# A change to a kernel

A Trainium2 kernel in raw Bass. Each change is traced through the code before it is run; then its result is given, and at the end why.

## The inputs

From the reference program:

~~~python
D_MODEL = 1024
BATCH = 1
SEQ = 1024
DEPTH = 2
GRID_W = 64
CTX_LEN = 256
N_MIXERS = 3
HEAD_DIM = 64
ROT_FREQS = HEAD_DIM // 4
ROPE_THETA = 10000.0
Q_BLOCK = 128
DIFF_HEADS = D_MODEL // (2 * HEAD_DIM)
DIFF_V_DIM = 2 * HEAD_DIM
SWA_Q_HEADS = D_MODEL // HEAD_DIM
SWA_KV_HEADS = 4
SWA_GROUP = SWA_Q_HEADS // SWA_KV_HEADS
WINDOW = 128
FOURIER_GROUPS = 4
FOURIER_GROUP_DIM = D_MODEL // FOURIER_GROUPS
N_GROUPS = 4
EXPERTS_PER_GROUP = 8
N_EXPERTS = N_GROUPS * EXPERTS_PER_GROUP
TOP_K = 2
D_EXPERT = 512
MOE_BLOCK = 128
EPS = 1e-6
NEG_INF = -1e30
kernel_name = 'hybrid_diffusion_trunk_diffattn_swa_fnet_hmoe'
_drawn_inputs = setup_inputs
def setup_inputs(seed: int = 0) -> dict:
    key = jax.random.key(seed)
    ks = iter(jax.random.split(key, 40))
    def nrm(shape, scale):
        return scale * jax.random.normal(next(ks), shape, jnp.float32)
    d = D_MODEL
    n_a = len(range(0, DEPTH, N_MIXERS))
    n_b = len(range(1, DEPTH, N_MIXERS))
    n_f = len(range(2, DEPTH, N_MIXERS))
    return {
        'x': nrm((BATCH, SEQ, d), 1.0),
        'c': nrm((BATCH, d), 1.0),
        'ctx': nrm((BATCH, CTX_LEN, d), 1.0),
        'c_ctx': nrm((d,), 1.0),
        'ada_w': nrm((DEPTH, d, 6 * d), 0.5 * d ** -0.5),
        'ada_b': nrm((DEPTH, 6 * d), 0.02),
        'norm1_g': 1.0 + nrm((DEPTH, d), 0.05),
        'norm2_g': 1.0 + nrm((DEPTH, d), 0.05),
        'a_wqkv': nrm((n_a, d, 3 * DIFF_HEADS * 2 * HEAD_DIM), d ** -0.5),
        'a_wo': nrm((n_a, DIFF_HEADS * DIFF_V_DIM, d), (DIFF_HEADS * DIFF_V_DIM) ** -0.5),
        'a_q_norm': 1.0 + nrm((n_a, HEAD_DIM), 0.05),
        'a_k_norm': 1.0 + nrm((n_a, HEAD_DIM), 0.05),
        'a_lambda_q1': nrm((n_a, HEAD_DIM), 0.1),
        'a_lambda_k1': nrm((n_a, HEAD_DIM), 0.1),
        'a_lambda_q2': nrm((n_a, HEAD_DIM), 0.1),
        'a_lambda_k2': nrm((n_a, HEAD_DIM), 0.1),
        'a_subln_g': 1.0 + nrm((n_a, DIFF_V_DIM), 0.05),
        'b_wqkv': nrm((n_b, d, (SWA_Q_HEADS + 2 * SWA_KV_HEADS) * HEAD_DIM), d ** -0.5),
        'b_wo': nrm((n_b, SWA_Q_HEADS * HEAD_DIM, d), (SWA_Q_HEADS * HEAD_DIM) ** -0.5),
        'b_q_norm': 1.0 + nrm((n_b, HEAD_DIM), 0.05),
        'b_k_norm': 1.0 + nrm((n_b, HEAD_DIM), 0.05),
        'b_sink': nrm((n_b, SWA_Q_HEADS), 0.5),
        'f_wo': nrm((n_f, d, d), d ** -0.5),
        'r_w1': nrm((DEPTH, d, N_GROUPS), d ** -0.5),
        'r_b1': nrm((DEPTH, N_GROUPS), 0.01),
        'r_w2': nrm((DEPTH, N_GROUPS, d, EXPERTS_PER_GROUP), d ** -0.5),
        'r_b2': nrm((DEPTH, N_GROUPS, EXPERTS_PER_GROUP), 0.01),
        'e_w13': nrm((DEPTH, N_EXPERTS, d, 2 * D_EXPERT), d ** -0.5),
        'e_w2': nrm((DEPTH, N_EXPERTS, D_EXPERT, d), D_EXPERT ** -0.5),
    }
def setup_inputs(seed=0):
    import zlib
    import numpy as np
    out = dict(_drawn_inputs(seed))
    spreads = {}
    factors = {'norm1_g': 4.963,
     'a_q_norm': 8.0,
     'a_k_norm': 8.0,
     'a_lambda_q1': 4.972,
     'a_lambda_q2': 8.0,
     'a_lambda_k2': 4.891,
     'a_subln_g': 3.336,
     'b_q_norm': 8.0,
     'b_k_norm': 8.0,
     'b_sink': 8.0,
     'r_b1': 8.0,
     'r_b2': 8.0}
    for name, (base, spread) in spreads.items():
        noise = np.random.default_rng([zlib.crc32(name.encode()), seed]).standard_normal(out[name].shape)
        drawn = base * np.exp(spread * noise) if base else spread * noise
        out[name] = __import__('jax').numpy.asarray(drawn.astype(out[name].dtype))
    for name, factor in factors.items():
        out[name] = (out[name] * factor).astype(out[name].dtype)
    return out
~~~

## The kernel

This version passes the check below. Parts that the changes do not touch are left out, as marked.

~~~python
import math
import concourse.bass as bass
from concourse import mybir
F32 = mybir.dt.float32
BF16 = mybir.dt.bfloat16
F32R = mybir.dt.float32r
I32 = mybir.dt.int32
ALU = mybir.AluOpType
ACT = mybir.ActivationFunctionType
AX = mybir.AxisListType.X
P = 128
D = 1024
KD = D // P
SEQ, CTX = 1024, 256
TX, TC = SEQ // P, CTX // P
TA = TX + TC
NTOK = SEQ + CTX
HALF = 512
# ... lines 19 to 59 left out
TILES = [TA, TX]
# ... lines 61 to 66 left out
def build(nc, x, c, ctx, c_ctx, ada_w, ada_b, norm1_g, norm2_g, a_wqkv, a_wo, a_q_norm, a_k_norm,
# ... lines 68 to 73 left out
    mod_d = dram("mod_d", [2, 2, 6 * D])
# ... lines 75 to 77 left out
    y_d = dram("y_d", [2 * NTOK, D])
# ... lines 79 to 104 left out
    wsel = sb("wsel", [P, 2, TA])
# ... lines 106 to 112 left out
    arena0_at = (arena0 + 63) // 64 * 64
    limit = nc.sbuf_usable_end
    class Arena:
        def __init__(self, tag, at=None):
            self.tag, self.at = tag, at or arena0_at
        def __call__(self, name, shape, dt=F32):
            size = (4 if dt != BF16 else 2) * math.prod(shape[1:])
            t = nc.alloc_sbuf_tensor_at(f"{self.tag}_{name}", shape, dt, offset=self.at)
            self.at += (size + 63) // 64 * 64
            assert self.at <= limit, (self.tag, name, self.at, limit)
            return t
    psum = nc.alloc_psum_tensor("psum", [P, 8, HALF], F32)
    def sem(name):
# ... lines 126 to 134 stand in the diff
            self.sem, self.base, self.n = sem(name), 0, 0
        def link(self, eng, ins):
            self.n += 1
            ins.then_inc(self.sem, 1)
            eng.wait_ge(self.sem, self.base + self.n)
        def trips(self, eng, n, body):
            if n == 1:
                return body(0)
            start, self.n = self.base + self.n, 0
            with eng.Fori(0, n) as i:
# ... lines 145 to 149 left out
    dvec, poolc = Chain("s_dve_chain"), Chain("s_pool_chain")
    def trips(eng, n, body, chain=None, links=0):
        if chain is None:
            if n == 1:
                return body(0)
            with eng.Fori(0, n) as i:
# ... lines 156 to 158 left out
        chain.trips(eng, n, body)
    def tile_steps(eng, tiles, step, chain=None, links=0):
# ... lines 161 to 163 left out
    def settled(eng, s, value):
        eng.wait_ge(s, value)
        if not isinstance(value, int):
            eng.sem_inc(s_settled, 1)
# ... lines 168 to 191 left out
    A = Arena("qkv", Q.at)
    qw = A("w", [P, 2, KD, HALF])
    rope = A("rope", [P, 2, 2, TA, HD])
    qsq = A("sq", [P, 2, HALF])
    qms = A("ms", [P, 2, 8])
    qrs = A("rs", [P, 2, 8])
    qxn = A("xn", [P, 2, HALF])
    qt1 = A("t1", [P, 2, HALF])
    qt2 = A("t2", [P, 2, HALF])
    qrot = A("rot", [P, 2, HALF])
    qstg = A("stg", [P, 2, 2, 4, P], F32R)
    after_qkv = A.at
    A = Arena("ada", after_qkv)
    PASS = 4 * HALF
    adaw = A("w", [P, 3, PASS])
    adab = A("b", [P, 6, HALF])
    crow = A("crow", [32, P])
    cs = A("cs", [P, 2, KD])
    A = Arena("prep1", after_qkv)
    vstg = A("vstg", [P, TA, 256])
    A = Arena("tail", arena0_at + 178304)
    pg2 = A("g2", [P, 2, D])
    pxt1 = A("x1", [P, 2, D])
    fg = nc.alloc_sbuf_tensor_at("last_g", [P, D], F32, offset=arena0_at + 178304)
    fxa = nc.alloc_sbuf_tensor_at("last_x", [P, 3, D], F32, offset=arena0_at + 178304 + 4 * D)
    A = Arena("prep")
# ... lines 218 to 220 left out
    pxt0 = nc.alloc_sbuf_tensor_at("prep_x", [P, 2, D], F32, offset=A.at)
# ... lines 222 to 234 left out
    for l, sections in enumerate([[("qk", 8, 0, TA), ("qk", 8, 0, TA), ("qk", 8, 1, TA), ("qk", 8, 1, TA), ("v", 0, 0, TA), ("v", 0, 0, TA)],
                                  [("kv", 4, 1, TA), ("qk", 8, 0, TX), ("qk", 8, 0, TX)]]):
        for chunk, (kind, heads, which, nt) in enumerate(sections):
# ... lines 238 to 245 left out
    def load_qkv(sp, l, chunk):
        C = chunk + 6 * l
        sp.wait_ge(s_qwfree, C + 1)
        sp.dma_start(qw[:, C % 2], WQKV[l].rearrange("(k p) n -> p k n", p=P)[:, :, part_of(l, chunk) * HALF:(part_of(l, chunk) + 1) * HALF]).then_inc(s_qw[C % 2], 16)
    def load_x(sp, l, t):
# ... lines 251 to 254 left out
        else:
            src = ctx[0, (t - TX) * P:(t - TX + 1) * P, :] if t >= TX else x[0, t * P:(t + 1) * P, :]
# ... lines 257 to 259 left out
    def load_y(sp, t):
        sp.dma_start(py2[:, t % 2], y_d[t * 2 * P:(t + 1) * 2 * P, :].rearrange("(p c) n -> p c n", c=2)).then_inc(s_px[t % 2], 16)
    def sp_ahead(sp, l):
        sp.wait_ge(s_fbtab, l + 1)
        if l == 0:
            for t in range(2):
                load_x(sp, 1, t)
            for s in range(2):
                sp.dma_start(pg2[:, s], mod_d[0, s:s + 1, 5 * D:].broadcast_to([P, D])).then_inc(s_pg, 16)
# ... lines 269 to 322 left out
    def pe_cond(pe, n):
# ... lines 324 to 327 left out
        for j in range(4):
            ins = nc.tensor.matmul(psum[32 * j:32 * j + 2, cond_bank(p), :], cs[:, :, k], adaw[:, n % 3, j * HALF:(j + 1) * HALF], start=(k == 0), stop=(k == KD - 1))
# ... lines 330 to 335 left out
    def pe_front(pe, l):
# ... lines 337 to 347 left out
        def product(u):
# ... lines 349 to 358 left out
            if u.n + 1 == len(units) or units[u.n + 1].chunk != u.chunk:
                pe.wait_ge(s_qacc, u.U + 1)
                pe.sem_inc(s_qwfree, 1)
# ... lines 362 to 369 left out
        if l == 0:
            pe.sem_inc(s_qwfree, 2)
# ... lines 372 to 396 left out
    def act_small_loads(act, step):
        if step == 0:
            act.dma_start(sinks[:, :], b_sink.broadcast_to([P, 16])).then_inc(s_small, 16)
            act.dma_start(subg[:, :], a_subln_g.rearrange("o e -> e o")).then_inc(s_small, 16)
            for l in range(2):
                act.dma_start(brt[:, l, 0:NG], r_b1[l:l + 1, :].broadcast_to([P, NG])).then_inc(s_small, 16)
                act.dma_start(brt[:, l, NG:], r_b2[l:l + 1].rearrange("o g e -> o (g e)").broadcast_to([P, NE])).then_inc(s_small, 16)
# ... lines 404 to 410 left out
    def act_first_loads(act):
# ... lines 412 to 414 left out
        for dst, src in vecs:
            act.dma_start(dst, src.broadcast_to([P, HD])).then_inc(s_adabias, 16)
        act.wait_ge(s_adazero, 1)
        for l in range(2):
            for j in range(4):
                act.dma_start(adab[32 * j:32 * j + 2, 3 * l:3 * l + 3], ada_b[l:l + 1, :].rearrange("o (p j n) -> j o p n", p=3, j=4)[j].broadcast_to([2, 3, HALF])).then_inc(s_adabias, 16)
    def act_put_mod(act, p):
        act.wait_ge(s_adasum, 4 * (p + 1))
        for j in range(4):
            act.dma_start(mod_d[p // 3, :, p % 3 * PASS + j * HALF:p % 3 * PASS + (j + 1) * HALF], adab[32 * j:32 * j + 2, p]).then_inc(s_adaput, 16)
    def act_front(act, l):
        units = UNIT[l]
        def weigh(t):
# ... lines 428 to 431 left out
            nc.scalar.activation(pu[:, t % 2], py2[:, t % 2, 0], ACT.Copy, scale=wsel[:, 0, t:t + 1]).then_inc(s_py0, 1)
        def square(t):
# ... lines 434 to 437 left out
            nc.scalar.activation(psq[:, t % 2], (pu if l else pxt0)[:, t % 2], ACT.Square, scale=1 / 32, accum_out=pss[:, t % 2:t % 2 + 1]).then_inc(s_pss, 1)
            if l:
                act.dma_start(xs_d[t * P:(t + 1) * P, :], pu[:, t % 2]).then_inc(s_pst[t % 2], 16)
        def put(t):
            s = int(t >= TX)
            act.wait_ge(s_ptp, TA * l + t + 1)
            for k in range(KD if l else KD // 2):
                ins = nc.scalar.activation(hT[:, k, t * P:(t + 1) * P], psum[:, 4 + 2 * (t % 2) + k // 4, (k % 4) * P:(k % 4 + 1) * P], ACT.Identity,
                                           bias=mod_b[:, l, s, k:k + 1], scale=mod_a[:, l, s, k:k + 1])
            ins.then_inc(s_pta, 1)
        def evac(u):
# ... lines 449 to 453 left out
            nc.scalar.activation(qstg[:, u.par, 0, 0:nb], psum[:, 2 + u.par, 0:nb * P].rearrange("p (b n) -> p b n", b=nb), ACT.Copy).then_inc(s_qhi, 1)
# ... lines 455 to 457 left out
        def take(u):
            act.wait_ge(s_qacc, u.U + 1)
            if u.kind == "v":
                at = (u.chunk - 4) * HALF
                nc.scalar.activation(V[:, u.t, at:at + HALF], psum[:, u.par, :], ACT.Copy).then_inc(s_qaccfree, 1)
            if u.kind == "kv":
                nc.scalar.activation(vstg[:, u.t, :], psum[:, u.par, 256:512], ACT.Copy)
            if u.heads:
                nc.scalar.activation(qsq[:, u.par, 0:u.heads * HD], psum[:, u.par, 0:u.heads * HD], ACT.Square, scale=1 / 8).then_inc(s_qsq, 1)
        if l == 0:
            act.sem_inc(s_qaccfree, 2)
            act.sem_inc(s_qst[0], 16)
            act.sem_inc(s_qst[1], 16)
# ... lines 471 to 512 left out
    def pool_rstd(pool, dst, src, half, ready, request):
        settled(pool, *request)
        poolc.link(pool, nc.gpsimd.tensor_scalar(src, src, EPS, None, ALU.add))
        nc.gpsimd.tensor_tensor(dst, src, half, ALU.pow).then_inc(ready, 1)
    def pool_front(pool, l):
# ... lines 518 to 520 left out
        def rotate(u):
# ... lines 522 to 528 left out
            for b in range(2):
                for a in range(2):
                    o = a * 32 + b * 16
                    sn = rope[:, u.which, 1, u.t, o:o + 16].unsqueeze(1).broadcast_to([P, heads, 16])
# ... lines 533 to 544 left out
    def dve_cond(dve, p):
        dve.wait_ge(s_adarow, 8 * (p + 1))
        for j in range(4):
            rows = slice(32 * j, 32 * j + 2)
            nc.vector.tensor_tensor(adab[rows, p], psum[rows, cond_bank(p), :], adab[rows, p], ALU.add).then_inc(s_adasum, 1)
    def dve_columns(dve, l):
        dve.wait_ge(s_colt, l + 1)
        cols = psum[:, 6 if l else 2, :].rearrange("p (b j r) -> p b j r", b=4, j=4)
        for s in range(2):
            nc.vector.tensor_copy(mod_b[:, l, s].rearrange("p (j b) -> p b j", b=4), cols[:, :, 0:2, s])
            ins = nc.vector.scalar_tensor_tensor(mod_a[:, l, s].rearrange("p (j b) -> p b j", b=4), cols[:, :, 2:4, s], 1.0,
                                                 normg[:, l].rearrange("p (j b) -> p b j", b=4), ALU.add, ALU.mult)
        ins.then_inc(s_cold, 1)
        dve.wait_ge(s_cold, l + 1)
    def dve_rope(dve, l):
        dvec.link(dve, nc.vector.tensor_scalar(gains[:, 2 * l], gains[:, 2 * l], SCALE, None, ALU.mult))
        for w in range(2):
            g = gains[:, 2 * l + w]
            gs = g.rearrange("p (a b f) -> p a b f", a=2, b=2)
            nc.vector.tensor_tensor(rope[:, w, 0], cst[:, C_COS:C_COS + TA * HD].rearrange("p (t d) -> p t d", d=HD),
                                    g.unsqueeze(1).broadcast_to([P, TA, HD]), ALU.mult)
            sn = cst[:, C_SIN:C_SIN + TA * HD].rearrange("p (t a b f) -> p t a b f", a=2, b=2, f=16)
            dst = rope[:, w, 1].rearrange("p t (a b f) -> p t a b f", a=2, b=2)
            for a in range(2):
                for b in range(2):
                    ins = nc.vector.tensor_tensor(dst[:, :, a, b, :], sn[:, :, a, b, :],
                                                  gs[:, a, 1 - b, :].unsqueeze(1).broadcast_to([P, TA, 16]), ALU.mult)
        ins.then_inc(s_rope, 1)
        dve.wait_ge(s_rope, l + 1)
    def dve_small(dve):
        nc.vector.tensor_copy(ident_h[:, :], ident)
        dvec.link(dve, nc.vector.memset(mask_h[:, :, :, :], 0.0))
# ... lines 577 to 580 left out
        dvec.link(dve, nc.vector.tensor_scalar(subg[:, :], subg[:, :], 1.0 - LAM_INIT, None, ALU.mult))
        dvec.link(dve, nc.vector.tensor_tensor(lamw[:, :, :], lamv[:, 0:4:2], lamv[:, 1:4:2], ALU.mult))
        nc.vector.reduce_sum(lams[:, 0:2], lamw[:, :, :], AX).then_inc(s_lam, 1)
    def dve_lambda(dve):
        dve.wait_ge(s_lam, 2)
        dvec.link(dve, nc.vector.tensor_tensor(neglam[:, :], lams[:, 3:4], lams[:, 2:3], ALU.subtract))
        dvec.link(dve, nc.vector.tensor_scalar(neglam[:, :], neglam[:, :], -LAM_INIT, None, ALU.add))
    def dve_front(dve, l):
        units = UNIT[l]
        def combine(t):
# ... lines 591 to 595 left out
            nc.vector.tensor_tensor(u, pxt1[:, t % 2], u, ALU.add).then_inc(s_pu, 1)
# ... lines 597 to 619 left out
        def rotate(u):
# ... lines 621 to 625 left out
            nc.vector.tensor_tensor(xn3, psum[:, par, 0:n].rearrange("p (h d) -> p h d", d=HD),
                                    qrs[:, par, 0:heads].unsqueeze(2).broadcast_to([P, heads, HD]), ALU.mult).then_inc(s_qxn, 1)
            dve.wait_ge(s_qxn, u.R + 1)
            dve.sem_inc(s_qaccfree, 1)
# ... lines 630 to 634 left out
            nc.vector.tensor_tensor(qrot[:, par, 0:n], qt1[:, par, 0:n], qt2[:, par, 0:n], ALU.add).then_inc(s_qrot, 1)
        if l == 0:
# ... lines 637 to 640 left out
            dve.sem_inc(s_qtr, 2)
            dve.sem_inc(s_qev, 2)
# ... lines 643 to 690 left out
    A = Arena("out", after_V)
    oT = A("oT", [P, KD, NTOK])
    A = Arena("att0", A.at)
# ... lines 694 to 698 left out
        A.at = KQ_AT + (n + 1) * 8 * D * 4
# ... lines 700 to 707 left out
    on = A("on", [P, 2, P])
# ... lines 709 to 714 left out
    A = Arena("att1")
# ... lines 716 to 718 left out
    A = Arena("att1b", KQ_AT)
# ... lines 720 to 723 left out
    def load_wo(sp, l):
        for n in range(2):
            sp.dma_start(wo[:, :, n * HALF:(n + 1) * HALF], [a_wo, b_wo][l][0, :, n * HALF:(n + 1) * HALF].rearrange("(k p) n -> p k n", p=P)).then_inc(s_pw[n], 16)
# ... lines 727 to 731 left out
    def load_head(sp, h, only=None):
# ... lines 733 to 783 left out
    def pe_att0(pe):
# ... lines 785 to 807 left out
        for n, (h, t) in enumerate(UNITS0):
# ... lines 809 to 825 left out
            if ins is None:
                pe.sem_inc(s_turn[2], 1)
# ... lines 828 to 842 left out
    def act_att0(act):
# ... lines 844 to 850 left out
        def square(n):
            act.wait_ge(s_raw, n + 1)
            nc.scalar.activation(osq[:, n % 2], raw[:, n % 2], ACT.Square, scale=P ** -0.5, accum_out=ssq[:, n % 2]).then_inc(s_sumsq, 1)
# ... lines 854 to 858 left out
        for n, (h, t) in enumerate(UNITS0):
# ... lines 860 to 865 left out
            nc.scalar.activation(aT0[:, n % 2, 0:nb, :], psum[:, 6, 0:nb * P].rearrange("p (b n) -> p b n", n=P), ACT.Copy).then_inc(s_took[0], 1)
# ... lines 867 to 873 left out
            if ins is None:
                act.sem_inc(s_took[2], 1)
# ... lines 876 to 881 left out
    def dve_att0(dve):
# ... lines 883 to 888 left out
        def weigh(n):
# ... lines 890 to 895 left out
            nc.vector.scalar_tensor_tensor(prob0[:, 2 * q, 0:width], prob0[:, 2 * q + 1, 0:width], coef[:, q], prob0[:, 2 * q, 0:width], ALU.mult, ALU.add).then_inc(s_mix, 1)
# ... lines 897 to 917 left out
    def pe_att1(pe):
# ... lines 919 to 949 left out
        for n, (t, j) in enumerate(UNITS1):
# ... lines 951 to 963 left out
            else:
                pe.sem_inc(s_turn[2], 1)
# ... lines 966 to 974 left out
    def act_att1(act):
# ... lines 976 to 991 left out
        for n, (t, j) in enumerate(UNITS1):
            act.wait_ge(s_turn[0], N0 + n + 1)
            nc.scalar.activation(aT1[:, n % 2, 0:4, :], psum[:, 6, :].rearrange("p (b n) -> p b n", n=P), ACT.Copy).then_inc(s_took[0], 1)
# ... lines 995 to 997 left out
            if total > 8:
                nc.scalar.activation(aT1[:, n % 2, 8:total, :], psum[:, 6, 0:(total - 8) * P].rearrange("p (b n) -> p b n", n=P), ACT.Copy).then_inc(s_took[2], 1)
            else:
                act.sem_inc(s_took[2], 1)
            expo(n + 2, 0)
    def dve_att1(dve):
        NU = len(UNITS1)
        def peak(n, m):
# ... lines 1006 to 1010 left out
            dvec.link(dve, nc.vector.reduce_max(mx[:, n % 2, m:m + 1], psum[:, 3 * m:3 * m + 3, :].rearrange("p b n -> p (b n)")[:, 0:width], AX, negate=True))
            nc.vector.tensor_tensor(nmax[:, n % 2, m:m + 1], mx[:, n % 2, m:m + 1], negsink[:, h:h + 1], ALU.min).then_inc(s_nmax, 1)
        def weigh(n):
# ... lines 1014 to 1017 left out
            dvec.link(dve, nc.vector.tensor_tensor(rden[:, q], den[:, q], es[:, q], ALU.add))
# ... lines 1019 to 1052 left out
    A = Arena("post")
# ... lines 1054 to 1056 left out
    A = Arena("postb", KQ_AT)
# ... lines 1058 to 1062 left out
    R = Arena("route", arena0_at + 178304)
# ... lines 1064 to 1079 left out
    A = Arena("postc", KQ_AT + 16 * D * 4)
# ... lines 1081 to 1083 left out
    def sp_post(sp, l):
        def step(t, par):
# ... lines 1086 to 1088 left out
            else:
                src = ctx[0, (t - TX) * P:(t - TX + 1) * P, :] if isinstance(t, int) and t >= TX else x[0, ds(t * P, P), :]
            sp.wait_ge(s_pinfree, T + 1)
            sp.dma_start(xt[:, par], src).then_inc(s_pin[par], 16)
            if isinstance(t, int) and t < 2 - l:
                for n, src in enumerate([mod_d[l, t:t + 1, 2 * D:3 * D], mod_d[l, t:t + 1, 3 * D:4 * D],
                                         mod_d[l, t:t + 1, 4 * D:5 * D], norm2_g[l:l + 1, :]]):
                    sp.dma_start(bc[:, t, n], src.broadcast_to([P, D])).then_inc(s_bc[t], 16)
# ... lines 1097 to 1099 left out
    def pe_post(pe, l):
# ... lines 1101 to 1114 left out
        def step(t, par):
# ... lines 1116 to 1118 left out
            for n in range(2):
                if first:
                    pe.wait_ge(s_pw[n], 16 * (l + 1))
                for k in range(KD):
                    ins = nc.tensor.matmul(psum[:, 2 * par + n, :], oT[:, k, t * P:(t + 1) * P], wo[:, k, n * HALF:(n + 1) * HALF], start=(k == 0), stop=(k == KD - 1))
# ... lines 1124 to 1128 left out
        if l == 0:
            pe.sem_inc(s_pinfree, 2)
# ... lines 1131 to 1135 left out
    def dve_pick(dve, l, t):
        V_ = nc.vector
        L = lambda ins: dvec.link(dve, ins)
# ... lines 1139 to 1147 left out
        L(V_.tensor_scalar(gone[:, :], gone[:, :], BIG, -BIG, ALU.mult, ALU.add))
        L(V_.tensor_tensor(egated[:, :].rearrange("p (g e) -> p g e", g=NG), logits[:, t, NG:].rearrange("p (g e) -> p g e", g=NG),
                           gone[:, :].unsqueeze(2).broadcast_to([P, NG, EPG]), ALU.add))
        first_of(egated[:, :], NE, ecode[:, :], tops[:, 1:2], chosen[:, 0, t])
        L(V_.scalar_tensor_tensor(egated[:, :], chosen[:, 0, t], -2 * BIG, egated[:, :], ALU.mult, ALU.add))
        first_of(egated[:, :], NE, ecode[:, :], tops[:, 2:3], chosen[:, 1, t])
        V_.tensor_tensor(edist[:, t:t + 1], tops[:, 2:3], tops[:, 1:2], ALU.subtract)
        L(V_.tensor_tensor(both[:, t], chosen[:, 0, t], chosen[:, 1, t], ALU.add))
        total = pre[:, t + 1] if t + 1 < TILES[l] else tot[:, :]
        return V_.tensor_tensor(total, pre[:, t], both[:, t], ALU.add)
    def dve_post(dve, l):
        for n in range(2):
            nc.vector.tensor_copy(rowmap[:, n], col(3 + 2 * l + n).broadcast_to([P, P]))
        nc.vector.tensor_copy(expmap[:, :], col(0).broadcast_to([P, P]))
        dvec.link(dve, nc.vector.memset(pre[:, 0], 0.0))
        if l == 0:
            dve.sem_inc(s_x1, 2)
            dve.sem_inc(s_rld, 2)
            dve.sem_inc(s_h2td, 1)
# ... lines 1167 to 1169 left out
        def logit(t, par):
            T = TA * l + t
            dve.wait_ge(s_rl, T + 1)
            nc.vector.tensor_tensor(logits[:, ds(t, 1), :].rearrange("p o n -> p (o n)"), psum[:, 6 + par, 0:NG + NE], brt[:, l, :], ALU.add).then_inc(s_rld, 1)
        def step(t, par):
            T = TA * l + t
            s = int(isinstance(t, int) and t >= TX)
            begin = isinstance(t, int) and t in (0, TX)
            if begin:
                dve.wait_ge(s_bc[s], 64 * (1 + l))
                nc.vector.scalar_tensor_tensor(bc[:, s, 2], bc[:, s, 2], 1.0, bc[:, s, 3], ALU.add, ALU.mult).then_inc(s_bcd, 1)
# ... lines 1181 to 1184 left out
            dvec.link(dve, nc.vector.tensor_tensor(x1[:, par], y, bc[:, s, 0], ALU.mult))
            dvec.link(dve, nc.vector.tensor_tensor(x1[:, par], x1[:, par], xt[:, par], ALU.add))
            dve.sem_inc(s_x1, 1)
            dve.sem_inc(s_pinfree, 1)
# ... lines 1189 to 1195 left out
            if later:
                logit(t - 1, 1 - par)
                dve.wait_ge(s_rld, 2 + T)
                dvec.link(dve, dve_pick(dve, l, t - 1))
        tile_steps(dve, TILES[l], step, dvec, 2)
# ... lines 1201 to 1204 left out
    def act_post(act, l):
        if l == 0:
            for s in s_x1st + s_h2st:
                act.sem_inc(s, 16)
            act.sem_inc(s_h2ta, 1)
        def lower(t, par):
            T = TA * l + t
            act.wait_ge(s_h2t, T + 1)
            nc.scalar.activation(h2T[:, par, 0:4, :], psum[:, 4, :].rearrange("p (b n) -> p b n", b=4), ACT.Copy).then_inc(s_h2ta, 1)
            act.dma_start(h2_d[ds(t * P, P), :], h2[:, par]).then_inc(s_h2st[par], 16)
        def step(t, par):
            T = TA * l + t
            act.wait_ge(s_x1, T + 3)
            nc.scalar.activation(xsq[:, par], x1[:, par], ACT.Square, scale=1 / 32, accum_out=xss[:, par:par + 1]).then_inc(s_x1ss, 1)
# ... lines 1219 to 1223 left out
        for s in s_x1st + s_h2st:
            act.wait_ge(s, 16 + 16 * (TA // 2 if l == 0 else (TA + TX) // 2))
    def pool_post(pool, l):
        def step(t, par):
            T = TA * l + t
            s = int(isinstance(t, int) and t >= TX)
# ... lines 1230 to 1232 left out
            nc.gpsimd.tensor_tensor(h2[:, par], hm[:, par], bc[:, s, 1], ALU.add).then_inc(s_h2, 1)
# ... lines 1234 to 1238 left out
    M = Arena("moe")
# ... lines 1240 to 1246 left out
    yo = M("yo", [P, 2, D])
    yof = M("yof", [P, D])
# ... lines 1249 to 1251 left out
    A = Arena("route1", M_X)
# ... lines 1253 to 1277 left out
    def dve_route(dve, l):
        nt, fb0 = TILES[l], NU[l]
        V_ = nc.vector
        L = lambda ins: dvec.link(dve, ins)
# ... lines 1282 to 1293 left out
        dve.sem_inc(s_exptab, 1)
        dve.wait_ge(s_rtm, 5 * l + 4)
        every = lambda row: row.unsqueeze(1).broadcast_to([P, nt, NE])
# ... lines 1297 to 1302 left out
        L(V_.tensor_scalar(fbn[:, 0], fbn[:, 0], 0.0, float(P - 1), ALU.max, ALU.add))
# ... lines 1304 to 1306 left out
        L(V_.tensor_tensor_scan(cum[:, :], ones[:, 0:NE], fbn[:, 0], 0.0, ALU.mult, ALU.add))
        V_.tensor_scalar(blkcount[:, l:l + 1], cum[:, NE - 1:NE], 1.0, None, ALU.add)
        L(V_.tensor_tensor(delta[:, :], cum[:, :], fbn[:, 0], ALU.subtract))
        L(V_.tensor_scalar(delta[:, :], delta[:, :], float(P), float(P * (fb0 + 1)), ALU.mult, ALU.add))
# ... lines 1311 to 1313 left out
        L(V_.tensor_tensor(p3, rank, b3, ALU.add))
# ... lines 1315 to 1323 left out
        V_.scalar_tensor_tensor(lane[:, :, 0:nt], blkf[:, :, 0:nt], -float(P), slot[:, :, 0:nt], ALU.mult, ALU.add)
        for q in range(2):
            ins = V_.tensor_tensor(onblk[:, q, 0:nt], iota[:, 0:NBT].unsqueeze(1).broadcast_to([P, nt, NBT]),
                                   blkf[:, q, 0:nt].unsqueeze(2).broadcast_to([P, nt, NBT]), ALU.is_equal)
            ins.then_inc(s_rt, 1)
        dve.wait_ge(s_rt, 2 * (l + 1))
        for q in range(2):
            V_.tensor_tensor(value[:, q, 0:nt, 1], onblk[:, q, 0:nt], cst[:, C_TOK:C_TOK + nt].unsqueeze(2).broadcast_to([P, nt, NBT]), ALU.mult)
            V_.tensor_tensor(onlane[:, q, 0:nt], iota.unsqueeze(1).broadcast_to([P, nt, P]),
                             lane[:, q, 0:nt].unsqueeze(2).broadcast_to([P, nt, P]), ALU.is_equal).then_inc(s_rtp, 1)
        dve.wait_ge(s_rtm, 5 * l + 5)
        V_.tensor_scalar(table[:, 1], psum[:, 2, NBT:2 * NBT], 0.0, float(EMPTY), ALU.is_equal, ALU.mult)
        L(V_.tensor_scalar(table[:, 0], psum[:, 2, NBT:2 * NBT], 256.0, -256.0, ALU.mult, ALU.add))
        L(V_.tensor_tensor(table[:, 0], psum[:, 2, 0:NBT], table[:, 0], ALU.add))
        L(V_.tensor_tensor(table[:, 0], table[:, 0], table[:, 1], ALU.add))
        L(V_.tensor_copy(rowtab[:, :], table[:, 0]))
        L(V_.tensor_scalar(toktab[:, :], rowtab[:, :], 1, None, ALU.arith_shift_right))
    def dve_shares(dve, l):
        nt = TILES[l]
        V_ = nc.vector
        L = lambda ins: dvec.link(dve, ins)
# ... lines 1345 to 1348 left out
        L(V_.tensor_scalar(u(2), eexp[:, 0:nt], 1.0, None, ALU.add))
        L(V_.reciprocal(u(0), u(2)))
        L(V_.tensor_tensor(wsel[:, 0, 0:nt], u(1), u(0), ALU.mult))
        L(V_.tensor_tensor(wsel[:, 1, 0:nt], eexp[:, 0:nt], wsel[:, 0, 0:nt], ALU.mult))
    def dve_fallback_table(dve, l):
        V_ = nc.vector
        L = lambda ins: dvec.link(dve, ins)
        L(V_.tensor_tensor(cmp_[:, :, :], cum[:, :].unsqueeze(1).broadcast_to([P, NFB, NE]),
                           iota[:, 0:NFB].unsqueeze(2).broadcast_to([P, NFB, NE]), ALU.is_le))
# ... lines 1358 to 1360 left out
        dve.sem_inc(s_fbtab, 1)
    def act_route(act, l):
# ... lines 1363 to 1367 left out
        for q in range(2):
            ins = nc.scalar.activation(value[:, q, 0:nt, 0], onblk[:, q, 0:nt], ACT.Copy, scale=col(1 + q))
# ... lines 1370 to 1376 left out
    def pe_route(pe, l):
# ... lines 1378 to 1390 left out
        nc.tensor.matmul(rank, rowmap[small, 0], byrank[small].unsqueeze(1).broadcast_to([NE, nt, NE]), start=False, stop=True)
# ... lines 1392 to 1402 left out
    s_used = sem("s_used")
    s_xg = [sem("s_xg0"), sem("s_xg1")]
    s_ys = [sem("s_ys0"), sem("s_ys1")]
    s_xt, s_xta, s_xtd, s_gate, s_sil, s_hh, s_ht, s_hte, s_y0, s_ya, s_yd, s_xz = [
        sem(n) for n in ("s_xt", "s_xta", "s_xtd", "s_gate", "s_sil", "s_hh", "s_ht", "s_hte", "s_y0", "s_ya", "s_yd", "s_xz")]
    UBASE = [0, NU[0]]
    def chunk_plan():
        plan, chunk, ready, done = [], [{}, {}], {}, {}
        steps, count = [0, 0], 0
        for l in range(2):
            for i in range(NU[l] + 1):
                new = []
                parts = {"half0": (i, 0), "up": (i, 1), "down": (i - 1, 2)}
# ... lines 1416 to 1431 left out
    def sp_moe_loads(sp, l, first, last):
# ... lines 1433 to 1435 left out
        for pl, i, new in PLAN:
            for n, r, piece in new:
# ... lines 1438 to 1440 left out
                    experts[r] = sp.value_load(exptab[0:1, r:r + 1], min_val=0, max_val=NE - 1)
                if n >= RING:
                    sp.wait_ge(s_used, FREED[n - RING])
                e = experts[r]
                src = w2v[:, ds(e, 1), :, :] if piece == 2 else w13v[:, ds(e, 1), 4 * piece:4 * piece + 4, :]
                sp.dma_start(ring[:, n % RING].rearrange("p k f -> p (k f)"), src.rearrange("p o k f -> p (o k f)")).then_inc(s_ring[n % RING], 16)
    def sp_moe_first(sp, l):
        sp.wait_ge(s_exptab, l + 1)
# ... lines 1449 to 1454 stand in the diff
        nu, base, xbase = NU[l], UBASE[l], UBASE[l] + l
        def gather(i):
            if i > nu:
                return
            if i >= 2:
                pool.wait_ge(s_xt, 2 * (xbase + i - 1))
            pool.indirect_dma_start(xg[:, i % 2], None, h2_d, bass.IndirectOffsetOnAxis(toktab[:, i:i + 1], 0),
                                    bounds_check=NTOK - 1, oob_is_err=False).then_inc(s_xg[i % 2], 16)
        def scatter(i):
            pool.wait_ge(s_ya, base + i + 1)
            pool.wait_ge(s_yd, base + i + 1)
            pool.indirect_dma_start(y_d, bass.IndirectOffsetOnAxis(rowtab[:, i:i + 1], 0), yo[:, i % 2], None,
# ... lines 1467 to 1481 left out
    def pe_moe(pe, l):
# ... lines 1483 to 1499 left out
        def gate_up(i):
            pe.wait_ge(s_xta, xbase + i + 1)
            pe.wait_ge(s_xtd, xbase + i + 1)
            for half in range(2):
# ... lines 1504 to 1511 left out
                ins.then_inc(s_used, 1)
        def down(i):
            pe.wait_ge(s_hte, base + i + 1)
            if base + i:
                pe.wait_ge(s_ya, base + i)
                pe.wait_ge(s_yd, base + i)
            arrived(i, 2)
            for h in range(2):
                for k in range(4):
                    for r, part in columns(i):
                        ins = nc.tensor.matmul(psum[part, 5 + h, :], hT2[:, k, part], ring[:, CHUNK[l][r, 2] % RING, k, h * HALF:(h + 1) * HALF],
                                               start=(k == 0), stop=(k == 3))
                ins.then_inc(s_used if h else s_y0, 1)
# ... lines 1525 to 1531 left out
        for i in range(nu + 1):
# ... lines 1533 to 1535 left out
            if i:
                down(i - 1)
# ... lines 1538 to 1540 left out
    def used_by(l, i, what):
        return READY[l, i, what]
    def act_moe(act, l):
        nu, base, xbase = NU[l], UBASE[l], UBASE[l] + l
        def take_x(i):
            act.wait_ge(s_xt, 2 * (xbase + i) + 1)
            nc.scalar.activation(xT[:, 0:4, :], psum[:, 2, :].rearrange("p (b n) -> p b n", b=4), ACT.Copy).then_inc(s_xta, 1)
# ... lines 1548 to 1550 left out
                act.wait_ge(s_hh, base + i)
            nc.scalar.activation(sg[:, :], psum[:, 0, :], ACT.Silu).then_inc(s_sil, 1)
        def take_y(i):
            act.wait_ge(s_used, used_by(l, i, "down"))
            if ys_need(l, i):
                act.wait_ge(s_ys[i % 2], ys_need(l, i))
            nc.scalar.activation(yo[:, i % 2, HALF:], psum[:, 6, :], ACT.Copy).then_inc(s_ya, 1)
        take_x(0)
        for i in range(nu + 1):
# ... lines 1560 to 1566 stand in the diff
        before = (NU[0] + 1 - i % 2) // 2 * l + i // 2
        return 16 * before + 16 * (i % 2 == 0) if before else 0
    def dve_moe(dve, l):
        nu, base, xbase = NU[l], UBASE[l], UBASE[l] + l
        def take_x(i):
            dve.wait_ge(s_xt, 2 * (xbase + i) + 2)
            nc.vector.tensor_copy(xT[:, 4:8, :], psum[:, 3, :].rearrange("p (b n) -> p b n", b=4)).then_inc(s_xtd, 1)
        def multiply(i):
            dve.wait_ge(s_sil, base + i + 1)
            dve.wait_ge(s_used, used_by(l, i, "up"))
            nc.vector.tensor_tensor(hh[:, :], psum[:, 1, :], sg[:, :], ALU.mult).then_inc(s_hh, 1)
        def take_h(i):
            dve.wait_ge(s_ht, base + i + 1)
            nc.vector.tensor_copy(hT2[:, :, :], psum[:, 4, :].rearrange("p (b n) -> p b n", b=4)).then_inc(s_hte, 1)
        def take_y(i):
# ... lines 1582 to 1588 stand in the diff
        for i in range(nu + 1):
            if i < nu:
                multiply(i)
                take_x(i + 1)
            if i:
                take_y(i - 1)
            if i < nu:
# ... lines 1596 to 1602 stand in the diff
        n = eng.snap(n, min_val=1, max_val=NFB + 1)
        before = counts.get((eng, 0), 0)
        counts[eng, l] = n
        with eng.Fori(0, n) as b:
            body(b, before + b)
    def fallback_slot(l, part):
        return (CHUNKS[l] + part) % RING
    def sp_fallback(sp, l):
# ... lines 1611 to 1613 left out
        sp.wait_ge(s_used, max(FREED[CHUNKS[l] + part - RING] for part in range(3)))
        if l == 0:
            sp.sem_inc(s_ope, 4)
        def body(b, B):
# ... lines 1618 to 1622 left out
            sp.dma_start(ring[:, fallback_slot(l, 2)].rearrange("p k f -> p (k f)"),
                         w2v[:, ds(e, 1), :, :].rearrange("p o k f -> p (o k f)")).then_inc(s_ow2, 16)
        fallback_loop(sp, l, body)
    def pool_fallback(pool, l):
        par = NU[l] % 2
        pool.wait_ge(s_xt, 2 * (UBASE[l] + NU[l] + l + 1))
        def body(b, B):
# ... lines 1630 to 1635 left out
            settled(pool, s_oea, 3 * B + 6)
            settled(pool, s_oed, 4 * B + 8)
            pool.indirect_dma_start(y_d, bass.IndirectOffsetOnAxis(sidx[:, :], 0), yof[:, :], None,
# ... lines 1639 to 1641 left out
    def pe_fallback(pe, l):
# ... lines 1643 to 1646 left out
        def body(b, B):
            pe.wait_ge(s_oea, 3 * B + 3)
            pe.wait_ge(s_oed, 4 * B + 4)
# ... lines 1650 to 1661 left out
            pe.wait_ge(s_oed, 4 * B + 5)
# ... lines 1663 to 1666 left out
            pe.wait_ge(s_oed, 4 * B + 7)
            pe.wait_ge(s_ow2, 16 * B + 16)
            pe.wait_ge(s_ya, base + nu)
            pe.wait_ge(s_yd, base + nu)
            for h in range(2):
                for k in range(4):
                    ins = nc.tensor.matmul(psum[:, 5 + h, :], hT2[:, k, :], ring[:, fallback_slot(l, 2), k, h * HALF:(h + 1) * HALF], start=(k == 0), stop=(k == 3))
            ins.then_inc(s_ope, 1)
        fallback_loop(pe, l, body)
    def act_fallback(act, l):
        if l == 0:
            act.sem_inc(s_oea, 3)
        def body(b, B):
            act.wait_ge(s_ope, 4 * B + 5)
            nc.scalar.activation(sg[:, :], psum[:, 0, :], ACT.Silu).then_inc(s_oea, 1)
# ... lines 1682 to 1688 stand in the diff
            dve.sem_inc(s_oed, 4)
        def body(b, B):
            dve.wait_ge(s_oea, 3 * B + 4)
            nc.vector.tensor_tensor(hh[:, :], psum[:, 1, :], sg[:, :], ALU.mult).then_inc(s_oed, 1)
            dve.wait_ge(s_ope, 4 * B + 6)
            nc.vector.tensor_copy(xT[:, 4:8, :], psum[:, 3, :].rearrange("p (b n) -> p b n", b=4)).then_inc(s_oed, 1)
# ... lines 1695 to 1708 stand in the diff
        return fxa[:, t] if t < 3 else fxb[:, t - 3]
# ... lines 1710 to 1757 stand in the diff
            for l in range(2):
                for part in (sp_front, sp_att, sp_post):
                    part(sp, l)
                    phase_end(sp)
                sp_moe_first(sp, l)
                phase_end(sp)
                sp_moe(sp, l)
                sp_ahead(sp, l)
                phase_end(sp)
            sp_last(sp)
        @block.gpsimd
        def _(pool):
            for l in range(2):
                for part in (pool_front, pool_att, pool_post):
                    part(pool, l)
                    phase_end(pool)
# ... lines 1774 to 1781 stand in the diff
                for part in (pe_front, pe_att, pe_post, pe_route, pe_moe):
                    part(pe, l)
                    phase_end(pe)
        @block.vector
        def _(dve):
            for l in range(2):
                for part in (dve_front, dve_att, dve_post, dve_route, dve_moe):
                    part(dve, l)
                    phase_end(dve)
            dve_last(dve)
        @block.scalar
        def _(act):
            for l in range(2):
                for part in (act_front, act_att, act_post, act_route, act_moe):
                    part(act, l)
                    phase_end(act)
# ... lines 1798 to 1848 left out
~~~

## The check

Each version is built for the chip and then run in the instruction-level simulator with its race detector on. The run must end, and the outputs must be finite and agree with the reference within bounds. A version can fail by a data race, a semaphore race, a deadlock, NaN or inf, wrong values, a read of memory that it has not written, or a refusal by the build. The simulator fills memory that was never written with NaN and refuses most reads of bytes that still belong to an earlier tile.

## Change 1, to the kernel above

~~~diff
--- before.py
+++ after.py
@@ -126,9 +126,12 @@
         return nc.alloc_semaphore(name)
     s_phase = sem("s_phase")
     phases = {}
-    def phase_end(eng):
+    def phase_end(eng, drain=True):
         phases[eng] = phases.get(eng, 0) + 1
-        eng.drain().then_inc(s_phase, 1)
+        if drain:
+            eng.drain().then_inc(s_phase, 1)
+        else:
+            eng.sem_inc(s_phase, 1)
         eng.wait_ge(s_phase, 5 * phases[eng])
     class Chain:
         def __init__(self, name):
@@ -1449,6 +1452,8 @@
         sp_moe_loads(sp, l, 0, HEAD)
     def sp_moe(sp, l):
         sp.wait_ge(s_xg[0], xg_count(l, 0))
+        if l:
+            sp.dma_start(fg[:, :], mod_d[1, 0:1, 5 * D:].broadcast_to([P, D])).then_inc(s_fg, 16)
         sp_moe_loads(sp, l, HEAD, 10 ** 6)
         sp_fallback(sp, l)
     def pool_moe(pool, l):
@@ -1560,7 +1565,7 @@
             if i < nu:
                 silu(i)
                 take_x(i + 1)
-            if i:
+            if i and l == 0:
                 take_y(i - 1)
         act_fallback(act, l)
     def ys_need(l, i):
@@ -1582,7 +1587,13 @@
             dve.wait_ge(s_y0, base + i + 1)
             if ys_need(l, i):
                 dve.wait_ge(s_ys[i % 2], ys_need(l, i))
-            nc.vector.tensor_copy(yo[:, i % 2, 0:HALF], psum[:, 5, :]).then_inc(s_yd, 1)
+            if l == 0:
+                nc.vector.tensor_copy(yo[:, i % 2, 0:HALF], psum[:, 5, :]).then_inc(s_yd, 1)
+            else:
+                dve.wait_ge(s_fg, 16)
+                nc.vector.tensor_tensor(yo[:, i % 2, 0:HALF], psum[:, 5, :], fg[:, 0:HALF], ALU.mult).then_inc(s_yd, 1)
+                dve.wait_ge(s_used, used_by(l, i, "down"))
+                nc.vector.tensor_tensor(yo[:, i % 2, HALF:], psum[:, 6, :], fg[:, HALF:], ALU.mult).then_inc(s_ya, 1)
         take_x(0)
         dve_shares(dve, l)
         dve_fallback_table(dve, l)
@@ -1596,7 +1607,7 @@
                 take_h(i)
         dve_fallback(dve, l)
     s_ow, s_ox, s_ope, s_oea, s_oed, s_oys, s_oidx = [sem(n) for n in ("s_ow", "s_ox", "s_ope", "s_oea", "s_oed", "s_oys", "s_oidx")]
-    s_ow2 = sem("s_ow2")
+    s_ow2, s_fg = sem("s_ow2"), sem("s_fg")
     counts = {}
     def fallback_loop(eng, l, body):
         n = eng.value_load(blkcount[0:1, l:l + 1], min_val=1, max_val=NFB + 1)
@@ -1682,7 +1693,10 @@
             act.wait_ge(s_ope, 4 * B + 6)
             nc.scalar.activation(xT[:, 0:4, :], psum[:, 2, :].rearrange("p (b n) -> p b n", b=4), ACT.Copy).then_inc(s_oea, 1)
             act.wait_ge(s_ope, 4 * B + 8)
-            nc.scalar.activation(yof[:, HALF:], psum[:, 6, :], ACT.Copy).then_inc(s_oea, 1)
+            if l == 0:
+                nc.scalar.activation(yof[:, HALF:], psum[:, 6, :], ACT.Copy).then_inc(s_oea, 1)
+            else:
+                act.sem_inc(s_oea, 1)
         fallback_loop(act, l, body)
     def dve_fallback(dve, l):
         if l == 0:
@@ -1695,14 +1709,19 @@
             dve.wait_ge(s_ope, 4 * B + 7)
             nc.vector.tensor_copy(hT2[:, :, :], psum[:, 4, :].rearrange("p (b n) -> p b n", b=4)).then_inc(s_oed, 1)
             dve.wait_ge(s_ope, 4 * B + 8)
-            nc.vector.tensor_copy(yof[:, 0:HALF], psum[:, 5, :]).then_inc(s_oed, 1)
+            if l == 0:
+                nc.vector.tensor_copy(yof[:, 0:HALF], psum[:, 5, :]).then_inc(s_oed, 1)
+            else:
+                nc.vector.tensor_tensor(yof[:, :], psum[:, 5:7, :].rearrange("p b n -> p (b n)"), fg[:, :], ALU.mult).then_inc(s_oed, 1)
         fallback_loop(dve, l, body)
-    s_fin, s_fyin = [sem("s_fin0"), sem("s_fin1")], [sem(f"s_fyin{n}") for n in range(4)]
-    s_fw, s_fm, s_fx, s_fxp, s_fg = sem("s_fw"), sem("s_fm"), sem("s_fx"), sem("s_fxp"), sem("s_fg")
+    s_fin, s_fyin = [sem("s_fin0"), sem("s_fin1")], [sem(f"s_fyin{n}") for n in range(TX)]
+    s_fw, s_fm, s_fx = sem("s_fw"), sem("s_fm"), sem("s_fx")
     s_fst = sem("s_fst")
     A = Arena("last")
     fy = A("y", [P, 4, 2, D])
-    fu = A("u", [P, TX, D])
+    fu = nc.alloc_sbuf_tensor_at("last_u", [P, TX, D], F32, offset=arena0_at + 6 * 4 * D * 4)
+    fyb = nc.alloc_sbuf_tensor_at("last_yb", [P, 3, 2, D], F32, offset=arena0_at + 6 * 4 * D * 4 + 4 * TX * D)
+    at_y = lambda t: fy[:, t % 4] if t < 4 or t == 7 else fyb[:, t - 4]
     SPARE = next(n for n in range(4, RING - 1) if not {n, n + 1} & {fallback_slot(1, part) for part in range(3)})
     fxb = nc.alloc_sbuf_tensor_at("last_xb", [P, 5, D], F32, offset=arena0_at + SPARE * 4 * D * 4)
     def last_x(t):
@@ -1710,48 +1729,35 @@
     def last_ahead(sp):
         for t in range(3):
             sp.dma_start(fxa[:, t], xs_d[t * P:(t + 1) * P, :]).then_inc(s_fin[0], 16)
-        sp.dma_start(fg[:, :], mod_d[1, 0:1, 5 * D:].broadcast_to([P, D])).then_inc(s_fg, 16)
         sp.wait_ge(s_used, used_by(1, len(UNITS[1]) - 1, "down"))
         for t in range(3, TX):
             sp.dma_start(fxb[:, t - 3], xs_d[t * P:(t + 1) * P, :]).then_inc(s_fin[1], 16)
     def sp_last(sp):
         for t in range(TX):
-            if t >= 4:
-                sp.wait_ge(s_fm, t - 3)
-            sp.dma_start(fy[:, t % 4], y_d[t * 2 * P:(t + 1) * 2 * P, :].rearrange("(p c) n -> p c n", c=2)).then_inc(s_fyin[t % 4], 16)
+            if t == 7:
+                sp.wait_ge(s_fm, 4)
+            sp.dma_start(at_y(t), y_d[t * 2 * P:(t + 1) * 2 * P, :].rearrange("(p c) n -> p c n", c=2)).then_inc(s_fyin[t], 16)
     def act_last(act):
         for t in range(TX):
-            act.wait_ge(s_fyin[t % 4], 16 * (t // 4 + 1))
-            nc.scalar.activation(fu[:, t], fy[:, t % 4, 0], ACT.Copy, scale=wsel[:, 0, t:t + 1]).then_inc(s_fw, 1)
+            act.wait_ge(s_fyin[t], 16)
+            nc.scalar.activation(fu[:, t], at_y(t)[:, 0], ACT.Copy, scale=wsel[:, 0, t:t + 1]).then_inc(s_fw, 1)
             if t >= 2:
                 store_out(act, t - 2)
         store_out(act, TX - 2)
         store_out(act, TX - 1)
         act.wait_ge(s_fst, 16 * TX)
     def store_out(act, t):
-        if t % 2:
-            act.wait_ge(s_fx, t // 2 + 1)
-        else:
-            act.wait_ge(s_fxp, t // 2 + 1)
+        act.wait_ge(s_fx, t + 1)
         act.dma_start(out[0, t * P:(t + 1) * P, :], fu[:, t]).then_inc(s_fst, 16)
     def dve_last(dve):
-        dve.wait_ge(s_fg, 16)
+        dve.wait_ge(s_fin[0], 48)
+        dve.wait_ge(s_fin[1], 80)
         for t in range(TX):
             dve.wait_ge(s_fw, t + 1)
             u = fu[:, t]
-            dvec.link(dve, nc.vector.scalar_tensor_tensor(u, fy[:, t % 4, 1], wsel[:, 1, t:t + 1], u, ALU.mult, ALU.add))
-            nc.vector.tensor_tensor(u, u, fg[:, :], ALU.mult).then_inc(s_fm, 1)
-            if t % 2:
-                dve.wait_ge(s_fm, t + 1)
-                dve.wait_ge(s_fin[0], 48)
-                dve.wait_ge(s_fin[1], 80)
-                nc.vector.tensor_tensor(u, last_x(t), u, ALU.add).then_inc(s_fx, 1)
-    def pool_last(pool):
-        pool.wait_ge(s_fin[0], 48)
-        pool.wait_ge(s_fin[1], 80)
-        for t in range(0, TX, 2):
-            pool.wait_ge(s_fm, t + 1)
-            nc.gpsimd.tensor_tensor(fu[:, t], last_x(t), fu[:, t], ALU.add).then_inc(s_fxp, 1)
+            nc.vector.scalar_tensor_tensor(u, at_y(t)[:, 1], wsel[:, 1, t:t + 1], u, ALU.mult, ALU.add).then_inc(s_fm, 1)
+            dve.wait_ge(s_fm, t + 1)
+            nc.vector.tensor_tensor(u, last_x(t), u, ALU.add).then_inc(s_fx, 1)
     with nc.Block() as block:
         @block.sync
         def _(sp):
@@ -1774,8 +1780,7 @@
                 pool_route(pool, l)
                 phase_end(pool)
                 pool_moe(pool, l)
-                phase_end(pool)
-            pool_last(pool)
+                phase_end(pool, False)
         @block.tensor
         def _(pe):
             for l in range(2):
~~~

### Trace

1. Hunks in order.
 - `phase_end(eng, drain=True)`: a False form increments `s_phase` with `sem_inc` in place of a drain.
 - `sp_moe`, l = 1: DMA of `mod_d[1, 0:1, 5*D:]` into `fg`, `s_fg` += 16, after the `s_xg[0]` wait.
 - `act_moe`: `take_y` only for l = 0.
 - `dve_moe.take_y`, l = 1: two multiplies by `fg` halves, banks 5 and 6, incrementing `s_yd` and `s_ya`.
 - `s_fg` is allocated earlier.
 - `act_fallback`, l = 1: a bare `s_oea` increment. `dve_fallback`, l = 1: the whole `yof` from banks 5 and 6 times `fg`.
 - Last stage: eight `s_fyin`, `fu` moved, new `fyb` and `at_y`, the `fg` load leaves `last_ahead`, the pool tail is removed, DVE does every add.
 - Pool's phase end after `pool_moe` passes False, in both layers.

2. Arithmetic. The old result was x + g·(w0·y0 + w1·y1). The new one stores g·y in `y_d` and forms w0·(g·y0) + w1·(g·y1) + x. Layer 1 has TX tiles only, so row 0 of `mod_d[1]` is the right gate for every token. Layer 0 still stores raw y, and its `weigh`/`combine` lines are unchanged. The values agree apart from rounding.

3. Operands. `tensor_tensor(yo[...], psum[:, 5, :], fg[:, 0:HALF])` has one PSUM and one SBUF input, which the Trainium skill's PSUM page allows (at most one tensor input from PSUM). `psum[:, 5:7, :]` flattened is 1024 contiguous fp32; `peak` already reads three banks that way with `reduce_max`. The shapes are [P, 1024] on all sides, so the build has nothing here to refuse.

4. Can `take_y` deadlock? For i = 0 at l = 1: DVE runs `multiply(0)`, `take_x(1)`, `take_h(0)`. At the next trip it runs `multiply(1)`, `take_x(2)`, then `take_y(0)`: `s_y0` >= base+1, `s_ys[0]` >= `ys_need(1, 0)`, `s_fg` >= 16, then `s_used` at "down" of block 0. PE's `down(0)` needs `s_hte`, `s_ya`/`s_yd` at base and a ring chunk; between h = 0 and h = 1 it has no wait. So the `s_used` wait is met without any further DVE step. `down(1)` waits for `s_ya` and `s_yd` at base+1, both now from DVE. A middle trip is the same shifted by one, and the last trip i = nu runs only `take_y(nu-1)`.

5. Is `s_ya` met by mixed increments? Layer 0's come from ACT and precede the phase barrier; layer 1's come from DVE. The totals stay base+i+1. Banks 5 and 6 are read after `s_y0` and "down", and rewritten after both counts. `yo` reuse is guarded by `ys_need` ahead of both writes.

6. Does ACT lose a needed wait? `silu` keeps its `s_hh` wait, and `take_x(i+1)` waits for a PE transpose count. `sg` and `xT` reuse did not rest on the `take_y` lines. Settled.

7. Fallback at l = 1. ACT waits `s_ope` >= 4B+8 and then increments from the sequencer, which does not mean its `xT` copy has finished. Could that release someone early? The consumers printed are 3B+3 on PE and 3B+6 on Pool, each needing all the increments of a trip, and 3B+4 on DVE, which silu must supply before PE can reach 4B+8. So the early increment cannot replace a missing one. DVE's `yof` write keeps the chain that the first half had.

8. The undrained Pool phase end. Without the drain, the scatter counts must be waited elsewhere, in lines 1467 to 1481 and 1639 to 1641, left out. Pool's index tile `sidx` is consumed by a scatter, so its producers must be waited before that. The printed lines show no Pool compute left open, and the count stays 5 per phase. Nothing shown fails.

9. Last stage. `fy` fills 0 to 32768 from the arena start. `fu` fills 98304 to 131072, `fyb` 131072 to 155648, below 178304. `fxb` starts at SPARE·16384 with 20480 bytes. With SPARE = 4 it ends at 86016 and is clear; with SPARE = 5 it would end at 102400 and touch `fu`. RING and CHUNKS are left out, so this stays unsettled. Tile 7 reuses `fy[:, 3]`; `s_fm` >= 4 covers tile 3's DVE read, and that read followed ACT's through `s_fw`. Tiles 4 to 6 use `fyb[0..2]`, each once. DVE waits for both `s_fin` counts before any add, then `s_fm` before its own in-place read. `store_out` waits `s_fx` >= t+1. This part is ordered.

10. `fg`'s bytes: `offset=arena0_at + 178304`, 4096 bytes. `R = Arena("route", arena0_at + 178304)` starts at the same byte, as does `pg2`. Who is still using route tiles when the DMA goes out? Layer 1's SP passes the route phase end, waits for `s_xg[0]`, and issues it. That gather needs only `toktab`. DVE at that time is at `take_x(0)`, which needs PE transposes of the gathered block, and only afterwards runs `dve_shares` (reads `eexp`, writes `u(..)`) and `dve_fallback_table` (reads `cum`, writes `cmp_`), ending with `dve.sem_inc(s_fbtab, 1)`.

11. Is there another order? The loads into this range in `sp_ahead` sit behind its `sp.wait_ge(s_fbtab, l + 1)`: `pg2` in layer 0 is one. That wait is the line that says DVE has left the route tiles. In `sp_moe` the new DMA comes before it, and `dve.wait_ge(s_fg, 16)` is placed only in `take_y`, after both DVE helpers. So nothing orders the DMA against those reads and writes, in either direction.

12. Do the live tiles lie in the first 4096 bytes of R? Lines 1064 to 1079 are left out. `eexp`, `cum` and `cmp_` must survive the gathers, and the other route arena, `route1`, starts at `M_X`, inside the moe arena, so R is their natural home. Their offsets in it are not shown. If the first 4 KiB hold only `chosen` or other dead pick tiles, the load is harmless.

13. Weighing. Steps 2 to 8 close, and step 9 rests on an unseen SPARE. The riskiest access is the early `fg` load over the start of the route arena without the `s_fbtab` wait. If a live tile shares those bytes, the detector should report a DMA write unordered with DVE, on every schedule. The forecast is a data race, with a pass close behind, since the tile offsets are unseen.

Verdict before the run: it fails with a data race (chance of passing: 47 in 100).

### Result

The version passed the check. It also gave the right result on a Trainium2 chip.

## Why change 1 passed

A near version failed with a semaphore race:

~~~text
SemaphoreRace: Activation (I-25355) waits for semaphore $238 s_fyin1 >= 16, which can be met by SP (I-2665) (incremented it to 16) and also by SP (I-2670) (incremented it to 32): on hardware the wait may pass after either.
~~~

From that version to this one:

~~~diff
--- before.py
+++ after.py
@@ -1715,5 +1715,5 @@
                 nc.vector.tensor_tensor(yof[:, :], psum[:, 5:7, :].rearrange("p b n -> p (b n)"), fg[:, :], ALU.mult).then_inc(s_oed, 1)
         fallback_loop(dve, l, body)
-    s_fin, s_fyin = [sem("s_fin0"), sem("s_fin1")], [sem(f"s_fyin{n}") for n in range(4)]
+    s_fin, s_fyin = [sem("s_fin0"), sem("s_fin1")], [sem(f"s_fyin{n}") for n in range(TX)]
     s_fw, s_fm, s_fx = sem("s_fw"), sem("s_fm"), sem("s_fx")
     s_fst = sem("s_fst")
@@ -1737,10 +1737,8 @@
             if t == 7:
                 sp.wait_ge(s_fm, 4)
-            sp.dma_start(at_y(t), y_d[t * 2 * P:(t + 1) * 2 * P, :].rearrange("(p c) n -> p c n", c=2)).then_inc(s_fyin[t % 4], 16)
-            if t == 3:
-                sp.wait_ge(s_fyin[0], 16)
+            sp.dma_start(at_y(t), y_d[t * 2 * P:(t + 1) * 2 * P, :].rearrange("(p c) n -> p c n", c=2)).then_inc(s_fyin[t], 16)
     def act_last(act):
         for t in range(TX):
-            act.wait_ge(s_fyin[t % 4], 16 * (t // 4 + 1))
+            act.wait_ge(s_fyin[t], 16)
             nc.scalar.activation(fu[:, t], at_y(t)[:, 0], ACT.Copy, scale=wsel[:, 0, t:t + 1]).then_inc(s_fw, 1)
             if t >= 2:
~~~

The riskiest place is the last stage's `y_d` loads. The kernel before the change let tiles t and t + 4 share a semaphore, but `sp.wait_ge(s_fm, t - 3)` stood before each load from tile 4 on. DVE increments `s_fm` only after ACT has passed its wait and weighed the earlier tile, so the two increments were never in flight together. The new `fyb` buffers remove that wait for tiles 4 to 6 and keep only `sp.wait_ge(s_fm, 4)` at tile 7.

The near version still had four semaphores. There `s_fyin1` was raised by the loads of tiles 1 and 5 (likely I-2665 and I-2670). Its extra `sp.wait_ge(s_fyin[0], 16)` after tile 3 orders only tile 0's load, so ACT's wait for 16 could be met by either load. Here `for n in range(TX)` and `then_inc(s_fyin[t], 16)` give each wait `act.wait_ge(s_fyin[t], 16)` exactly one increment.

The deciding rule is in the message, and the Trainium skill's DMA page agrees: two DMAs in flight on one semaphore can fill each other's count, and the page gives each slot in flight its own. The near version on a chip: not run.

The trace in hindsight. Step 13 went wrong. Steps 10 and 11 rightly found that no printed wait on `s_fbtab` precedes the new `fg` load, but the forecast then assumed that a live route tile lies in its 4096 bytes. Step 12 admitted that this was not shown, yet step 13 made it the forecast. The race detector reported none, and the chip run gave the right result; which tiles lie there is not printed.

Step 9 missed the real risk. It took the `s_fm` wait only as protection of the buffer `fy[:, 3]` and closed with "This part is ordered", without recounting `s_fyin`. The removed `sp.wait_ge(s_fm, t - 3)` had also kept shared counts apart. The printed `sem(f"s_fyin{n}") for n in range(TX)`, `then_inc(s_fyin[t], 16)` and `act.wait_ge(s_fyin[t], 16)` show one load and one threshold per semaphore, which closes it. Step 1 listed "eight `s_fyin`" but no step asked why eight. The byte sums of step 9 recount correctly.

To carry over. When extra buffers let a reuse wait be dropped, check whether that wait also kept two DMAs off one semaphore at once. If it did, give each load that is waited for by itself its own semaphore, or order the later load's increment after the earlier load's wait or after the increments that this wait counts.
